# A change to a kernel

A Trainium2 kernel in raw Bass. Each change is traced through the code before it is run; then its result is given, and at the end why.

## The inputs

From the reference program:

~~~python
D_MODEL = 1024
BATCH = 1
SEQ = 128
DEPTH = 2
DEC_BATCH = 1
DEC_SEQ = 256
PAST_LEN = 128
GRID_W = 64
HEAD_DIM = 64
N_Q_HEADS = 8
N_KV_HEADS = 2
GROUP = N_Q_HEADS // N_KV_HEADS
ATT_W = N_Q_HEADS * HEAD_DIM
KV_W = N_KV_HEADS * HEAD_DIM
N_FREQ = HEAD_DIM // 4
ROPE_THETA = 10000.0
CONV_W = 512
POOL_W = 512
POOL_SIZES = (2, 4, 8, 16)
POOL_GROUPS = 4
POOL_GC = POOL_W // POOL_GROUPS
N_BRANCH = 4
BRANCH_W = 512
D_FF = -(-(8 * D_MODEL) // (3 * 256)) * 256
BLOCK = 128
WINDOW = 128
EPS = 1e-6
NEG = -1e30
kernel_name = "hybrid_diffusion_prefix_trunk_step"
_drawn_inputs = setup_inputs
def setup_inputs(seed: int = 0) -> dict:
    key = jax.random.key(seed)
    ks = jax.random.split(key, 32)
    n = lambda k, s, sc: jax.random.normal(k, s, jnp.float32) * sc
    n_in = 2 * ATT_W + 4 * KV_W + 3 * CONV_W + POOL_W + N_BRANCH * D_MODEL
    cshape = (DEC_BATCH, DEPTH, PAST_LEN, N_KV_HEADS, HEAD_DIM)
    return {
        'x_prompt': n(ks[0], (BATCH, SEQ, D_MODEL), 1.0),
        'x_sample': n(ks[1], (DEC_BATCH, DEC_SEQ, D_MODEL), 1.0),
        'cache_k_attn': n(ks[2], cshape, 1.0),
        'cache_v_attn': n(ks[3], cshape, 1.0),
        'cache_k_win': n(ks[4], cshape, 1.0),
        'cache_v_win': n(ks[5], cshape, 1.0),
        'c': n(ks[6], (DEC_BATCH, D_MODEL), 1.0),
        'c_ctx': n(ks[7], (D_MODEL,), 1.0),
        'w_mod': n(ks[8], (DEPTH, D_MODEL, 6 * D_MODEL), 0.5 * D_MODEL ** -0.5),
        'b_mod': n(ks[9], (DEPTH, 6 * D_MODEL), 0.01),
        'g_mix': 1.0 + n(ks[10], (DEPTH, D_MODEL), 0.02),
        'g_ffn': 1.0 + n(ks[11], (DEPTH, D_MODEL), 0.02),
        'w_in': n(ks[12], (DEPTH, D_MODEL, n_in), D_MODEL ** -0.5),
        'gq_attn': 1.0 + n(ks[13], (DEPTH, HEAD_DIM), 0.02),
        'gk_attn': 1.0 + n(ks[14], (DEPTH, HEAD_DIM), 0.02),
        'gq_win': 1.0 + n(ks[15], (DEPTH, HEAD_DIM), 0.02),
        'gk_win': 1.0 + n(ks[16], (DEPTH, HEAD_DIM), 0.02),
        'sink_win': n(ks[17], (DEPTH, N_Q_HEADS), 0.5),
        'conv_w': n(ks[18], (DEPTH, 3, CONV_W), 3 ** -0.5),
        'pool_w': n(ks[19], (DEPTH, POOL_GROUPS, POOL_GC, POOL_GC), POOL_GC ** -0.5),
        'pool_scale': 1.0 + n(ks[20], (DEPTH, POOL_W), 0.1),
        'w_branch': n(ks[21], (DEPTH, N_BRANCH, BRANCH_W, D_MODEL), BRANCH_W ** -0.5),
        'w_out': n(ks[22], (DEPTH, D_MODEL, D_MODEL), D_MODEL ** -0.5),
        'w_gate_up': n(ks[23], (DEPTH, D_MODEL, 2 * D_FF), D_MODEL ** -0.5),
        'w_down': n(ks[24], (DEPTH, D_FF, D_MODEL), D_FF ** -0.5),
    }
def setup_inputs(seed=0):
    import zlib
    import numpy as np
    out = dict(_drawn_inputs(seed))
    spreads = {}
    factors = {'cache_k_attn': 6.536,
     'cache_v_attn': 5.238,
     'cache_k_win': 5.266,
     'cache_v_win': 4.307,
     'b_mod': 3.164,
     'g_mix': 2.835,
     'g_ffn': 7.342,
     'gq_attn': 8.0,
     'gk_attn': 2.848,
     'gq_win': 8.0,
     'gk_win': 2.725,
     'sink_win': 8.0,
     'pool_scale': 2.87}
    for name, (base, spread) in spreads.items():
        noise = np.random.default_rng([zlib.crc32(name.encode()), seed]).standard_normal(out[name].shape)
        drawn = base * np.exp(spread * noise) if base else spread * noise
        out[name] = __import__('jax').numpy.asarray(drawn.astype(out[name].dtype))
    for name, factor in factors.items():
        out[name] = (out[name] * factor).astype(out[name].dtype)
    return out
~~~

## The kernel

This version passes the check below. Parts that the changes do not touch are left out, as marked.

~~~python
from contextlib import ExitStack
import numpy as np
import concourse.bass as bass
import concourse.mybir as mybir
P = 128
F32 = mybir.dt.float32
F32R = mybir.dt.float32r
ALU = mybir.AluOpType
ACT = mybir.ActivationFunctionType
AXX = mybir.AxisListType.X
DEPTH = 2
D = 1024
DC = D // P
T_LAT, T_CTX = 256, 128
T = T_LAT + T_CTX
TT = T // P
# ... lines 17 to 28 left out
EPS = 1e-6
# ... lines 30 to 36 left out
LOOKAHEAD = 3
RING = 4
# ... lines 39 to 41 left out
V_BMOD, V_GMIX, V_GFFN, V_CONV, V_PSC, V_GAIN = 0, 48, 56, 64, 76, 80
NV = 84
NVX = NV + 4
M_SH1, M_SC1, M_G1, M_SH2, M_SC2, M_G2 = range(0, 48, 8)
K_ID, K_PERM, K_HEAD, K_MEAN = 0, 128, 256, 258
NK_FIRST = 260
K_MASK, K_COS, K_SIN, K_EDGE = 260, 516, 772, 1028
NK = 1028 + 128
# ... lines 50 to 83 left out
def plan():
    units, slab_of = [], []
    def add(kind, indices, K, slab):
# ... lines 87 to 130 left out
    for i, at in reversed(list(enumerate((6, 7, 7, 7, 8, 9, 10, 11, 12, 13)))):
# ... lines 132 to 166 left out
    for x, at in enumerate((2, 4, 6, 8, 10, 12)):
# ... lines 168 to 181 left out
        at = base["down"] + 1 + 2 * (x - 20)
# ... lines 183 to 196 left out
def packed(arrays):
    w = np.zeros((DEPTH, S, P, SLAB), np.float32)
    for l in range(DEPTH):
        for s, what in enumerate(SLABS):
# ... lines 201 to 203 left out
            elif kind == "pair":
                rows = arrays["w_in"][l].reshape(DC, P, -1).transpose(1, 0, 2)
# ... lines 206 to 208 left out
            elif kind == "heads":
                rows = arrays["w_branch"][l, what[1]].reshape(2, 4, 64, D).transpose(0, 2, 1, 3).reshape(P, 4, D)
# ... lines 211 to 219 left out
    mod = arrays["w_mod"].reshape(DEPTH, DC, P, 24, 256).transpose(0, 3, 2, 1, 4).reshape(DEPTH, 24, P, SLAB)
# ... lines 221 to 224 left out
assert U % RING == 0 and S % RING == 0
class Signal:
    def __init__(self, sem, per_layer, before=0, step=1):
        self.sem, self.per_layer, self.before, self.step = sem, per_layer, before, step
    def __call__(self, l, k):
        return self.sem, (l * self.per_layer + (k + self.before + 1)) * self.step
class Steps:
    def __init__(self, sem, sizes, name):
        self.sem, self.sizes, self.name = sem, sizes, name
# ... lines 234 to 246 left out
def program(nc, io, sizes):
    with ExitStack() as ctx:
        base = (nc.sbuf_base + 63) // 64 * 64
        top = base
        def place(name, shape, dt=F32, at=None):
            nonlocal top
            size = (2 if dt == mybir.dt.bfloat16 else 4) * int(np.prod(shape[1:]))
            size = (size + 31) // 32 * 32
            if at is None:
                at, top = top, top + size
            place.end = at + size
            return nc.alloc_sbuf_tensor_at(name, shape, dt, offset=at)
        raw = place("raw", [P, RING, SLAB])
        w_hi = place("w_hi", [P, RING, DC * P], F32R)
        w_lo = place("w_lo", [P, RING, DC * P], F32R)
# ... lines 262 to 266 left out
        G = top
# ... lines 268 to 273 left out
        Z = G + 2 * 16 * T * 4
        merged = place("merged", [P, DC, T], at=Z)
        gate_t = place("gate_t", [P, 4, T], at=Z + DC * T * 4)
# ... lines 277 to 286 left out
        pin = place("pin", [P, 2, PL], at=Z)
        ps_a = place("ps_a", [P, PL], at=place.end)
        ps_b = place("ps_b", [P, PL], at=place.end)
        cz = place("cz", [P, ZL], at=place.end)
        cy = place("cy", [P, 2, ZL - 1], at=place.end)
        cu = place("cu", [P, 2, T], at=place.end)
        cgb = place("cgb", [P, 2, T], at=place.end)
# ... lines 294 to 299 stand in the diff
        cond_sg = place("cond_sg", [2 * DC, 2, P], at=place.end)
        start_w = place("start_w", [P, 4, SLAB], at=place.end)
        assert place.end <= Z
        q_at = top
        q_hi = place("q_hi", [P, 8, T], F32R)
        q_lo = br_lo[:, 8:16, :]
        x_sq = place("x_sq", [P, 2, T], at=q_at)
        x_acc = place("x_acc", [P, T], at=place.end)
        k_hi = place("k_hi", [P, 2, PAST + T], F32R)
        vals = place("vals", [P, 2, 1 + TT, KVW])
# ... lines 310 to 320 left out
        cond_all = place("cond_all", [P, 2, D], at=q_at + 3 * T * 4)
        mod_t = place("mod_t", [P, 2, D], at=place.end)
        unread = place("unread", [P, D], mybir.dt.bfloat16, at=place.end)
# ... lines 324 to 330 left out
        const = place("const", [P, NK])
        cond = place("cond", [P, DC, 32])
        cond_t = place("cond_t", [P, 2, 2 * DC], at=A0 + 4096)
        vec_all = place("vec_all", [P, DEPTH, NVX])
        vec = place("vec", [P, NVX])
# ... lines 336 to 340 left out
        sink = place("sink", [P, DEPTH, NQ])
        nsink = place("nsink", [P, NQ])
        st = place("st", [P, 80])
        exponent = place("exponent", [P, 1])
        mod_sums = place("mod_sums", [P, 6, 2, 2])
        dot_sums = mod_sums[:, 0, :, :]
        q_rs = place("q_rs", [P, 10, 2 * TT])
        assert top <= nc.sbuf_usable_end, (top, nc.sbuf_usable_end)
        x_ms, x_rs = st[:, 0:3], st[:, 4:7]
# ... lines 350 to 355 stand in the diff
            return ctx.enter_context(nc.psum_tensor(name, shape, F32))
        bank = psum("bank", [P, RING, 512])
        sc = psum("sc", [P, 2, 512])
        tr = psum("tr", [P, 2, 512])
        def signal(name, per_layer, before=0, step=1):
            return Signal(ctx.enter_context(nc.semaphore(name)), per_layer, before, step)
        slab_in = [signal(f"slab_in{s}", S // RING, step=32) for s in range(RING)]
        start_in = [signal(f"start_in{s}", 0, step=32) for s in range(6)]
        mod_in = [signal(f"mod_in{s}", 0, step=32) for s in range(2)]
        late_in = [signal(f"late_in{s}", 1, step=32) for s in range(4)]
        dot_in = [signal(f"dot_in{s}", 0, step=16) for s in range(2)]
        cond_in = signal("cond_in", 0, step=16)
        cond_stored = signal("cond_stored", 0, step=16)
        tail_in = [signal(f"tail_in{s}", 0, step=32) for s in range(3)]
        unit_done = signal("unit_done", U, before=RING)
        x_stat = signal("x_stat", 2)
# ... lines 372 to 389 left out
        turned = signal("turned", 0)
# ... lines 391 to 411 left out
        x_squared = signal("x_squared", 16, before=8)
        ff_tanh = signal("ff_tanh", FC)
        ff_hi = signal("ff_hi", FC)
        cond_tanh = signal("cond_tanh", 0)
        lo_ready = signal("lo_ready", U, before=8)
        vec_ready = signal("vec_ready", 1)
        x_ms_ready = signal("x_ms_ready", 2)
# ... lines 419 to 449 left out
        x_ready = signal("x_ready", 16, before=8)
        ff_prod = signal("ff_prod", FC)
        ff_split = signal("ff_split", FC)
        evicted = signal("evicted", 0)
# ... lines 454 to 458 left out
        x_summed = signal("x_summed", 14, before=7)
        pads_zeroed = signal("pads_zeroed", 2)
        merge_done = signal("merge_done", 24)
        window_sums = signal("window_sums", 4)
        pool_step = ctx.enter_context(nc.semaphore("pool_step"))
        loaded = signal("loaded", 0, step=16)
        loaded_all = signal("loaded_all", 0, step=16)
        vectors_in = signal("vectors_in", 0, step=16)
        tok_in = signal("tok_in", 0, step=16)
        past_in = signal("past_in", 1, step=16 * 2)
        vals_in = signal("vals_in", 1, step=16 * 2)
        pw_in = signal("pw_in", 1, step=16)
        kv_stored = signal("kv_stored", 1, step=16 * 4)
        y_stored = signal("y_stored", 0, step=16)
        block = ctx.enter_context(nc.Block())
        def load_vector(engine, k):
            rows = [
                (V_BMOD, 48, io["b_mod"]), (V_GMIX, 8, io["g_mix"]), (V_GFFN, 8, io["g_ffn"]),
                (V_CONV, 12, io["conv_w"]), (V_PSC, 4, io["pool_scale"]),
            ]
            if k < 5:
                r, n, src = rows[k]
                src = src.rearrange("l a (k p) -> (a k) l p", p=P) if k == 3 else src.rearrange("l (k p) -> k l p", p=P)
                engine.dma_start(vec_raw[r:r + n, :, :], src).then_inc(vectors_in.sem, 16)
            elif k < 9:
                g = k - 5
                src = io[("gq_attn", "gk_attn", "gq_win", "gk_win")[g]].unsqueeze(1).unsqueeze(0)
                engine.dma_start(vec_raw[V_GAIN + g:V_GAIN + g + 1, :, :].rearrange("a l (r c) -> a l r c", r=2),
                                 src.broadcast_to([1, DEPTH, 2, HD])).then_inc(vectors_in.sem, 16)
            else:
                src = io["sink_win"].rearrange("l h -> (l h)").unsqueeze(0)
                engine.dma_start(sink[:, :, :].rearrange("p l h -> p (l h)"), src.broadcast_to([P, DEPTH * NQ]))\
                    .then_inc(vectors_in.sem, 16)
        tail_bank = [sc[:, 0, :], sc[:, 1, :], tr[:, 1, :]]
        tail_slab = [tail_h0[:, :], tail_h1[:, :], tail_w[:, :]]
        tail_row = [next_row[:, 0, :], next_row[:, 1, :], mod_row[:, 0, :]]
        start_bank = [bank[:, 3, :], tr[:, 1, :], sc[:, 0, :], sc[:, 1, :]]
# ... lines 496 to 506 left out
        def attn_bank(i):
            n = len(attention_step(i)[1])
            return tr[:, 0, 512 - P * n:512].rearrange("p (c q) -> p c q", c=n)
# ... lines 510 to 513 left out
        late_bank = [sc[:, 0, :], sc[:, 1, :], tr[:, 1, :], bank[:, (N_F + 3) % RING, :]]
        late_w = [mod_w[:, 0, :], mod_w[:, 1, :], late_w0[:, :], late_w1[:, :]]
        late_row = [mod_row[:, 0, :], mod_row[:, 1, :], next_row[:, 0, :], next_row[:, 1, :]]
        cond_row = nc.dram_tensor("cond_row", (2, D), F32, kind="Internal").ap()
        def run_hooks(engine, l, n, it, hook, takes, mid):
# ... lines 519 to 523 left out
            if following:
                with engine.If(l < DEPTH - 1):
# ... lines 526 to 529 left out
        def load_mod(engine, w, l, at, done):
            rows = io["w_mod_pack"][l, at].rearrange("a p c -> p (a c)")
            for part in (slice(SLAB // 2, SLAB), slice(0, SLAB // 2)):
                engine.dma_start(w[:, part], rows[:, part]).then_inc(done, 16)
        def weights_of(n, to):
            u = UNITS[n]
            K, j, slot = u["K"], u["part"], u["slab"] % RING
            if u["shape"] == "pair":
                dst = to[:, n % RING, :].rearrange("p (k g c) -> p k g c", k=DC, g=2)
                return dst, raw[:, slot, :].rearrange("p (k g i c) -> p k g i c", k=DC, g=2, i=2)[:, :, :, j, :]
            dst = to[:, n % RING, 0:K * P].rearrange("p (k c) -> p k c", k=K)
            return dst, raw[:, slot, 0:K * 2 * P].rearrange("p (k c) -> p k c", k=K)[:, :, P * j:P * j + P]
        @block.sync
        def _(sp):
            def slab(l, s, it=0, per=0):
                slot = s % RING
                layer = l % DEPTH if s < 2 and not isinstance(l, int) else l
                before, wrap = (s - RING) % S, U if s < RING else 0
                sp.wait_ge(*lo_ready(l, LAST_UNIT[before] - wrap + it * (2 * per)))
                dst, done = raw[:, slot, :], slab_in[slot].sem
                half = slab_width(s) // 2
                at = bass.ds(s + it * per, 1) if per else slice(s, s + 1)
                rows = io["w_pack"][layer, at].rearrange("a p c -> p (a c)")
                for part in (slice(0, half), slice(half, 2 * half)):
                    sp.dma_start(dst[:, part], rows[:, part]).then_inc(done, 16)
# ... lines 555 to 565 stand in the diff
                g = start_group(k)
                load_mod(sp, start_slot(k), 0, slice(g, g + 1), start_in[k % 6].sem)
            sp.dma_start(const[:, NK_FIRST:], io["const"][:, NK_FIRST:]).then_inc(loaded_all.sem, 16)
            sp.wait_ge(*cond_row_ready(0, 0))
            sp.dma_start(cond_row.rearrange("c (k p) -> (c k) p", p=P), cond_sg[:, 1, :]).then_inc(cond_stored.sem, 16)
            a0, a1 = UNITS[N_AC]["slab"], UNITS[N_O]["slab"]
            f1, d0 = UNITS[N_F + 4]["slab"], UNITS[N_D]["slab"]
            assert (a1 - a0) == 16 and (d0 - f1) == 20
            stores = UNITS[N_P + 8]["slab"]
            with sp.Fori(0, DEPTH) as l:
                for s in range(2, a0):
                    if s == stores:
                        for m, name in enumerate(("attn", "win")):
# ... lines 579 to 582 left out
                            sp.dma_start(io["v_" + name][0, l].rearrange("t h c -> t (h c)"), vals[:, m, TT, :])\
                                .then_inc(kv_stored.sem, 16)
                    slab(l, s)
                with sp.Fori(0, 2) as it:
                    for s in range(a0, a0 + 8):
                        slab(l, s, it, 8)
                for s in range(a1, f1):
                    slab(l, s)
                with sp.Fori(0, 5) as it:
                    for s in range(f1, f1 + 4):
                        slab(l, s, it, 4)
                for s in range(d0, S):
                    slab(l, s)
                with sp.If(l < DEPTH - 1):
                    slab(l + 1, 0)
                    slab(l + 1, 1)
            for k in range(2 * TT):
                t, half = k // 2, slice(D // 2 * (k % 2), D // 2 * (k % 2) + D // 2)
                sp.wait_ge(*result_out[k % 2](0, t))
                to = io["y_sample"][0, P * t:P * t + P, half] if t < 2 else io["y_prompt"][0, :, half]
                sp.dma_start(to, tok[:, t, half]).then_inc(y_stored.sem, 16)
            sp.wait_ge(*kv_stored(DEPTH - 1, 0))
            sp.wait_ge(*y_stored(0, 2 * TT - 1))
        @block.tensor
        def _(pe):
            def parts(n, k):
                K = UNITS[n]["K"]
                a = slice(k * P, k * P + P)
                return w_hi[:, n % RING, a], w_lo[:, n % RING, a]
# ... lines 612 to 629 left out
            def out_bank(n):
                u = UNITS[n]
                b = (u["i"] % 4) if u["kind"] == "down" else n % RING
                return bank[:, b, 0:T]
# ... lines 634 to 654 left out
            def statistics(l, which):
                pe.wait_ge(*x_summed(l, 7 * which - 1))
                pe.wait_ge(*x_squared(l, 8 * which - 1))
                for t in range(TT):
                    part = slice(P * t, P * t + P)
                    pe.matmul(tr[:, 0, t:t + 1], x_acc[:, part], const[:, K_MEAN:K_MEAN + 1], start=True, stop=False)
                    ins = pe.matmul(tr[:, 0, t:t + 1], x_sq[:, 1, part], const[:, K_MEAN:K_MEAN + 1], start=False, stop=True)
                ins.then_inc(x_stat.sem, 1)
# ... lines 663 to 681 left out
            def hook(l, what, i, it):
                if what == "mod":
# ... lines 684 to 687 left out
                    mod_matmul(sc[:, slot, :], mod_w[:, slot, :], mod_sum.sem)
                elif what == "sel":
                    pe.wait_ge(*mod_row_ready(0, mod_index(i, it)))
                    mod_turn(sc[:, i % 2, :], mod_row[:, i % 2, :], mod_col.sem)
# ... lines 692 to 699 left out
                elif what == "rnorm":
                    pe.wait_ge(*q_rs_ready(l, i))
                    claim(0)
                    for t in range(TT):
                        for g in range(2):
                            c = 2 * t + g
                            ins = pe.matmul(tr[64 * g:64 * g + 64, 0, P * t:P * t + P],
# ... lines 707 to 709 left out
                elif what == "vt":
                    pe.wait_ge(*v_copied(l, i))
                    claim(0)
                    for t in range(TT):
                        ins = pe.transpose(tr[:, 0, P * t:P * t + P], v_t[:, i, P * t:P * t + P], ident)
                    ins.then_inc(v_turned.sem, 1)
                    reader[0] = v_ready(l, i)
                elif what == "kout":
                    pe.wait_ge(*k_ready(l, i))
                    claim(0)
                    pe.transpose(tr[:, 0, 0:P], q_mix[:, i, CTX], ident).then_inc(k_turned.sem, 1)
                    reader[0] = k_out_ready(l, i)
                elif what == "cache":
                    pe.wait_ge(*past_in(l, 0))
                    claim(0)
                    pe.transpose(tr[:, 0, 0:P], k_past[:, i, :], ident).then_inc(past_turned.sem, 1)
                    reader[0] = past_split(l, i)
                elif what == "scores":
# ... lines 728 to 734 left out
                    for n, c in enumerate(cs):
                        for r, (q_, k_) in enumerate(((q_lo, k_hi[:, m, :]), (q_hi, k_lo[m]), (q_hi, k_hi[:, m, :]))):
                            for g in range(2):
                                a = slice(64 * g, 64 * g + 64)
                                ins = pe.matmul(sc[:, g, nk * n:nk * n + nk], q_[a, 4 * m + c, P * t:P * t + P], k_[a, ks],
                                                start=r == 0, stop=r == 2)
                    ins.then_inc(scores.sem, 1)
                elif what == "probsT":
# ... lines 743 to 745 left out
                    for g in range(2):
                        for b in range(3 if attention_step(i)[2] < 2 else 2):
                            ins = pe.transpose(tr[:, g, P * b:P * b + P], prob[:, i % 2, g, P * b:P * b + P], ident)
                    ins.then_inc(probs_turned.sem, 1)
                    reader[0] = reader[1] = probs_t_ready(l, i)
                elif what == "attn":
# ... lines 752 to 758 left out
                    for n in range(len(cs)):
                        to = slice(512 - P * (len(cs) - n), 512 - P * (len(cs) - n) + P)
                        for b, v in enumerate(tiles):
                            for g in range(2):
                                ins = pe.matmul(tr[64 * g:64 * g + 64, 0, to], vals[:, m, v, 64 * g:64 * g + 64],
                                                prob_t[:, i % 2, g, b + n, :], start=b == 0, stop=v == tiles[-1])
                    ins.then_inc(attn_out.sem, 1)
                elif what == "pool":
# ... lines 767 to 769 left out
                    pe.wait_ge(*lo_ready(l, n + 4))
                    for to, at in ((LAT, 16), (CTX, 32 + T_LAT)):
                        ins = pe.matmul(bank[:, n % RING, to], pw[:, i, :], pin[:, i % 2, at:at + to.stop - to.start],
                                        start=True, stop=True)
                    ins.then_inc(pooled.sem, 1)
# ... lines 775 to 781 stand in the diff
                    pe.wait_ge(*x_ready(0, k - RING - 8))
# ... lines 783 to 811 stand in the diff
                    three_units(0, N_Q, lambda k: h_ready(0, k), range(2 * j - 2, 2 * j))
            three_units(0, N_Q, lambda k: h_ready(0, k), range(6, 8))
            with pe.Fori(0, DEPTH) as l:
                reader.clear()
                reader[1] = tail_ready(l, -1)
# ... lines 817 to 836 left out
                def late(x):
                    pe.wait_ge(*late_in[x](l, 0))
                    if x == 3:
                        pe.wait_ge(*x_ready(l, 7))
# ... lines 841 to 843 left out
                statistics(l, 1)
# ... lines 845 to 863 left out
                with pe.If(l < DEPTH - 1):
# ... lines 865 to 869 left out
                    statistics(l + 1, 0)
# ... lines 871 to 876 left out
            pe.wait_ge(*x_ready(DEPTH - 1, 15))
            for k in range(2 * TT):
                if k >= RING:
                    pe.wait_ge(*result_out[k % 2](0, (k - RING) // 2))
                for c in range(4):
                    ins = pe.transpose(bank[:, k % RING, P * c:P * c + P],
                                       x[:, 4 * (k % 2) + c, P * (k // 2):P * (k // 2) + P], ident)
                ins.then_inc(turned.sem, 1)
        @block.scalar
        def _(act):
            def split(l, n, it=0, per=0):
                u = UNITS[n]
                s = u["slab"]
                act.wait_ge(*slab_in[s % RING](l, s // RING + it * (per // 2 // RING)))
                act.wait_ge(*unit_done(l, n - RING + it * per))
                to, src = weights_of(n, w_hi)
                act.copy(to, src).then_inc(hi_ready.sem, 1)
            def post(l, n, it=0, per=0):
# ... lines 895 to 911 left out
                if kind == "norm":
# ... lines 913 to 917 left out
                    act.copy(q_raw[:, i % 3, :], ps).then_inc(q_copied.sem, 1)
                elif kind == "v":
                    act.copy(v_t[:, i, :], ps).then_inc(v_copied.sem, 1)
                elif kind == "u":
                    act.copy(cu[:, i % 2, :], ps).then_inc(conv_in.sem, 1)
                elif kind == "gb":
                    act.copy(cgb[:, i % 2, :], ps).then_inc(conv_in.sem, 1)
                elif kind == "pv":
# ... lines 926 to 930 left out
                    act.copy(pin[:, i % 2, 32 + T_LAT:32 + T], ps[:, CTX]).then_inc(pool_in.sem, 1)
                elif kind == "gate":
# ... lines 933 to 938 left out
                    act.activation(gate_t[:, i % 4, :], ps, ACT.Tanh, scale=0.5).then_inc(gate_ready.sem, 1)
                elif kind == "a":
                    act.activation(ff_t[:, i % 2, :], ps, ACT.Tanh, scale=0.5).then_inc(ff_tanh.sem, 1)
# ... lines 942 to 944 left out
            def square(l, k):
                act.wait_ge(*x_ready(l, k))
                if k % 8 == 1:
                    act.wait_ge(*x_stat(l, k // 8))
                else:
                    act.wait_ge(*x_summed(l, (k - 2) // 8 * 7 + (k - 2) % 8))
                act.activation(x_sq[:, k % 2, :], x[:, k % 8, :], ACT.Square).then_inc(x_squared.sem, 1)
            def hook(l, what, i, it):
# ... lines 953 to 962 left out
                elif what == "mod":
# ... lines 964 to 967 left out
                    act.copy(mod_row[:, i % 2, :], sc[:, i % 2, 0:2 * P]).then_inc(mod_row_ready.sem, 1)
                elif what == "cond_next":
                    act.wait_ge(*late_ready(l, 3))
                    act.dma_start(cond_all[:, :, :].rearrange("p c k -> p (c k)"),
                                  cond_row.rearrange("c k -> (c k)").unsqueeze(0).broadcast_to([P, 2 * D])).then_inc(cond_in.sem, 16)
# ... lines 973 to 978 left out
                elif what == "load_tail_next":
                    act.wait_ge(*(ff_split(l, FC - 1) if i == 2 else unit_done(l, N_D - 1)))
                    load_mod(act, tail_slab[i], (l + 1) % DEPTH, slice(DOTS // 2 + i, DOTS // 2 + i + 1),
# ... lines 982 to 985 left out
                elif what == "kout":
                    act.wait_ge(*k_turned(l, i))
                    act.copy(k_out[:, i, :], tr[:, 0, 0:P]).then_inc(k_out_ready.sem, 1)
                elif what == "cache":
                    act.wait_ge(*past_turned(l, i))
                    act.copy(k_hi[:, i, 0:PAST], tr[:, 0, 0:P]).then_inc(past_hi.sem, 1)
                elif what == "split":
                    act.wait_ge(*(k_ready(l, i) if i < 2 else q_mixed(l, i)))
                    to, src = qk_of(i)
                    act.copy(to[0], src).then_inc(qk_hi.sem, 1)
                elif what == "scores":
# ... lines 997 to 1001 left out
                    for n, c in enumerate(cs):
                        for g in range(2):
                            k, r = len(cs) * g + n, 2 * t + g
                            ins = act.activation(prob[:, i % 2, g, nk * n:nk * n + nk], sc[:, g, nk * n:nk * n + nk], ACT.Exp,
                                                 scale=q_rs[:, 2 + 4 * m + c, r:r + 1], bias=s_nm[i % 2][:, k:k + 1],
                                                 accum_out=s_sum[i % 2][:, k:k + 1])
# ... lines 1008 to 1010 left out
                elif what == "probsT":
# ... lines 1012 to 1017 left out
                    act.copy(prob_t[:, i % 2, :, 0:nb, :], tr[:, :, 0:P * nb].rearrange("p g (b q) -> p g b q", b=nb))\
                        .then_inc(probs_t_ready.sem, 1)
                elif what == "attn":
                    act.wait_ge(*attn_out(l, i))
                    act.copy(attended(br_hi, i), attn_bank(i)).then_inc(attn_hi.sem, 1)
                elif what == "conv":
                    act.wait_ge(*conv_ready(l, i))
                    act.copy(br_hi[:, i, LAT], cy[:, i % 2, 0:T_LAT])
                    act.copy(br_hi[:, i, CTX], cy[:, i % 2, T_LAT + 1:T + 1]).then_inc(conv_hi.sem, 1)
                elif what == "poolsplit":
                    act.wait_ge(*pooled(l, i))
                    n = BASE["pv"] + 8 * (i // 2) + i % 2
                    act.activation(br_hi[:, 4 + i, :], bank[:, (n + 1) % RING, 0:T], ACT.Identity,
                                   scale=vec[:, V_PSC + i:V_PSC + i + 1]).then_inc(pool_hi.sem, 1)
            def norm(l, which, start=None):
                shift = (M_SH1, M_SH2)[which]
                for d in range(DC):
# ... lines 1035 to 1041 left out
                    for c, part in enumerate((LAT, CTX)):
                        ins = act.activation(h_hi[:, d, part], nx[:, d % 4, part], ACT.Identity,
                                             scale=gain[:, which, d, c:c + 1], bias=modc[:, shift + d, c:c + 1])
                    ins.then_inc(h_hi_ready.sem, 1)
                    if which == 0 and d == 4:
                        split(l, LOOKAHEAD)
            def slot(l, n, it=0, per=0):
                if n + LOOKAHEAD >= U:
                    with act.If(l < DEPTH - 1):
                        split(l + 1, n + LOOKAHEAD - U)
                elif n:
                    split(l, n + LOOKAHEAD, it, per)
                run_hooks(act, l, n, it, hook, ("load", "mod", "cond_next", "load_next", "load_tail_next"), MID[n])
                post(l, n, it, per)
# ... lines 1056 to 1080 stand in the diff
                for n in range(0, N_AC):
                    slot(l, n)
                for it in range(2):
                    for n in range(N_AC, N_AC + 16):
                        slot(l, n, it, 16)
# ... lines 1086 to 1089 left out
                for j in range(4):
                    act.wait_ge(*late_sum(l, j))
                    act.copy(late_row[j], late_bank[j][:, 0:2 * P]).then_inc(late_row_ready.sem, 1)
# ... lines 1093 to 1100 left out
                with act.If(l < DEPTH - 1):
                    for j in range(3):
                        act.wait_ge(*tail_sum(0, j))
                        act.copy(tail_row[j], tail_bank[j][:, 0:2 * P]).then_inc(tail_row_ready.sem, 1)
                    norm(l + 1, 0)
            for k in range(1, 2 * TT, 2):
                act.wait_ge(*turned(0, 1 + DC + 2 * DEPTH + k))
                act.copy(tok[:, k // 2, D // 2:], bank[:, k % RING, :]).then_inc(result_out[1].sem, 1)
        @block.vector
        def _(dve):
            chain = Steps(dve_step, sizes, "dve")
            def split(l, n, it=0, per=0):
                dve.wait_ge(*hi_ready(l, n + it * per))
                to, src = weights_of(n, w_lo)
                hi, _ = weights_of(n, w_hi)
                dve.tensor_tensor(to, src, hi.bitcast(F32), ALU.subtract).then_inc(lo_ready.sem, 1)
            def lo_part(to, x_, hi, scale=None):
                if scale is None:
                    return dve.tensor_tensor(to, x_, hi.bitcast(F32), ALU.subtract)
                return dve.scalar_tensor_tensor(to, x_, scale, hi.bitcast(F32), ALU.mult, ALU.subtract)
            def residual(l, n, k):
                u = UNITS[n]
                b = (u["i"] % 4) if u["kind"] == "down" else n % RING
                g = (M_G1 if k < 8 else M_G2) + k % 8
                for c, part in enumerate((LAT, CTX)):
                    xs = x[:, k % 8, part]
                    ins = dve.scalar_tensor_tensor(xs, bank[:, b, part], modc[:, g, c:c + 1], xs, ALU.mult, ALU.add)
                ins.then_inc(x_ready.sem, 1)
            def before_split(l, n, it, per):
                u = UNITS[n]
                kind, i = u["kind"], u["i"]
                ps = bank[:, n % RING, 0:T]
# ... lines 1133 to 1149 left out
                elif kind == "proj":
# ... lines 1151 to 1154 left out
                    if b == 0:
                        dve.scalar_tensor_tensor(merged[:, d, :], t, 1.0, ps, ALU.add, ALU.mult).then_inc(merge_begun.sem, 1)
                    else:
                        dve.scalar_tensor_tensor(t, t, 1.0, ps, ALU.add, ALU.mult).then_inc(merge_product.sem, 1)
# ... lines 1159 to 1197 left out
            def hook(l, what, i, it):
# ... lines 1199 to 1203 left out
                elif what == "dot_next":
# ... lines 1205 to 1211 left out
                    for c, (sem, value) in enumerate((dot_first(0, j), dot_both(0, j))):
                        dve.scalar_tensor_tensor(unread[:, :], mod_t[:, i % 2, :], 1.0, cond_all[:, c, :], ALU.mult, ALU.mult,
                                                 accum_out=dot_sums[:, i % 2, c:c + 1]).then_inc(sem, 1)
# ... lines 1215 to 1225 left out
                elif what == "stat":
# ... lines 1227 to 1233 left out
                    if i < 2:
                        dve.tensor_scalar(q_ms[i % 2], ms, EPS, None, ALU.add).then_inc(q_ms_ready.sem, 1)
                    else:
                        dve.tensor_scalar(q_ms[i % 2], ms, EPS, SCALE ** -2, ALU.add, ALU.mult).then_inc(q_ms_ready.sem, 1)
# ... lines 1238 to 1248 left out
                    dve.tensor_tensor(mix[:, LAT], mix[:, LAT], q_rot[:, :], ALU.add).then_inc(q_mixed.sem, 1)
                elif what == "rnorm":
# ... lines 1251 to 1253 left out
                    dve.tensor_tensor(mix, mix, tr[:, 0, 0:T], ALU.mult).then_inc(k_ready.sem, 1)
                elif what == "cache":
                    dve.wait_ge(*past_hi(l, i))
                    lo_part(k_lo[i][:, 0:PAST], tr[:, 0, 0:P], k_hi[:, i, 0:PAST]).then_inc(past_split.sem, 1)
# ... lines 1258 to 1322 left out
                elif what == "poolsplit":
                    n = BASE["pv"] + 8 * (i // 2) + i % 2
                    dve.wait_ge(*pool_hi(l, i))
                    lo_part(br_lo[:, 4 + i, :], bank[:, (n + 1) % RING, 0:T], br_hi[:, 4 + i, :],
                            vec[:, V_PSC + i:V_PSC + i + 1]).then_inc(pool_split.sem, 1)
            def mean_square(l, which):
                dve.wait_ge(*x_stat(l, which))
                dve.tensor_scalar(x_ms, tr[:, 0, 0:TT], EPS, None, ALU.add).then_inc(x_ms_ready.sem, 1)
            def norm(l, which, start=None):
                sc_, g_ = (M_SC1, M_SC2)[which], (V_GMIX, V_GFFN)[which]
                shift, full = (M_SH1, M_SH2)[which], {}
                def gains(d, n, columns_in, k):
                    dve.wait_ge(*columns_in)
                    dve.scalar_tensor_tensor(gain[:, which, d:d + n, :], modc[:, sc_ + d:sc_ + d + n, :], 1.0,
                                             vec[:, g_ + d:g_ + d + n].unsqueeze(2).broadcast_to([P, n, 2]),
                                             ALU.add, ALU.mult).then_inc(gain_ready.sem, 1)
                    dve.wait_ge(*gain_ready(l, k))
                def normed(d):
                    if d >= 4:
                        dve.wait_ge(*h_hi_ready(l, 8 * which + d - 4))
                    dve.tensor_tensor(nx[:, d % 4, :], x[:, d, :], tr[:, 0, 0:T], ALU.mult).then_inc(x_normed.sem, 1)
                def whole(d):
                    dve.wait_ge(*x_normed(l, 8 * which + d))
                    for c, part in enumerate((LAT, CTX)):
                        ins = dve.tensor_scalar(nf[:, d % 4, part], nx[:, d % 4, part], gain[:, which, d, c:c + 1],
                                                modc[:, shift + d, c:c + 1], ALU.mult, ALU.add)
# ... lines 1349 to 1371 left out
            def slot(l, n, it=0, per=0):
# ... lines 1373 to 1375 left out
                if n + LOOKAHEAD >= U:
                    with dve.If(l < DEPTH - 1):
                        split(l + 1, n + LOOKAHEAD - U)
                elif n:
                    split(l, n + LOOKAHEAD, it, per)
                run_hooks(dve, l, n, it, hook, ("sel", "dot_next"), MID[n])
                if not first:
                    before_split(l, n, it, per)
                after_split(l, n, it, per)
            made, ff_made = {}, {}
            dve.nop().then_inc(lo_ready.sem, 8)
# ... lines 1387 to 1395 stand in the diff
            dve.wait_ge(*s)
            for c in range(2):
                dve.tensor_scalar(cond[:, :, c], cond_t[:, 0, DC * c:DC * c + DC], 0.5, None, ALU.mult)\
                    .then_inc(cond_ready.sem, 1)
# ... lines 1400 to 1412 stand in the diff
                dve.wait_ge(*vec_ready(l, 0))
                s = chain.made(dve.tensor_scalar(nsink[:, :], sink[:, bass.ds(at, 1), :].rearrange("p a v -> p (a v)"),
                                                 -1.0, None, ALU.mult))
                dve.wait_ge(*s)
            def start(j):
                for k in (2 * j, 2 * j + 1):
                    g = start_group(k)
# ... lines 1420 to 1430 stand in the diff
            with dve.Fori(0, DEPTH) as l:
                chain.enter("layer", l)
                for n in range(0, N_AC):
                    slot(l, n)
                for it in range(2):
# ... lines 1436 to 1441 left out
                mean_square(l, 1)
# ... lines 1443 to 1456 left out
                with dve.If(l < DEPTH - 1):
                    mean_square(l + 1, 0)
                    vectors(l + 1, (l + 1) % DEPTH)
                    norm(l + 1, 0)
                    split(l + 1, LOOKAHEAD)
# ... lines 1462 to 1465 left out
                chain.leave(DEPTH)
            for k in range(0, 2 * TT, 2):
                dve.wait_ge(*turned(0, 1 + DC + 2 * DEPTH + k))
                dve.tensor_copy(tok[:, k // 2, 0:D // 2], bank[:, k % RING, :]).then_inc(result_out[0].sem, 1)
        @block.gpsimd
        def _(pool):
            chain = Steps(pool_step, sizes, "pool")
            def add_square(l, k):
                if k % 8 in (0, 7):
                    return
                pool.wait_ge(*x_squared(l, k))
                if k % 8 == 1:
                    pool.tensor_tensor(x_acc[:, :], x_sq[:, 0, :], x_sq[:, 1, :], ALU.add).then_inc(x_summed.sem, 2)
                    return
                pool.wait_ge(*x_summed(l, k // 8 * 7 + k % 8 - 1))
                pool.tensor_tensor(x_acc[:, :], x_acc[:, :], x_sq[:, k % 2, :], ALU.add).then_inc(x_summed.sem, 1)
            def window(l, i):
# ... lines 1483 to 1486 left out
                s = chain.made(pool.tensor_tensor(ps_a[:, 1:PL], p[:, 0:PL - 1], p[:, 1:PL], ALU.add))
                src, dst, size, lo = ps_a, ps_b, 2, 1
                while size < w:
# ... lines 1490 to 1492 left out
                    s = chain.made(pool.tensor_tensor(dst[:, a:b], src[:, a - hf:b - hf], src[:, a + hf:b + hf], ALU.add))
                    src, dst, size, lo = dst, src, 2 * size, a
                pool.wait_ge(*s)
                edge = const[:, K_EDGE + 32 * i:K_EDGE + 32 * i + 32].rearrange("p (s e) -> p s e", e=8)
                for sq_, at, step in ((0, 16, T_LAT - 8), (1, 32 + T_LAT, T_CTX - 8)):
                    for e in range(2):
                        v = src[:, at + e * step:at + e * step + 8]
                        ins = pool.tensor_tensor(v, v, edge[:, 2 * sq_ + e, :], ALU.mult)
                ins.then_inc(window_sums.sem, 1)
            def merge(l, i, it):
# ... lines 1503 to 1505 left out
                if i >= 8:
                    pool.wait_ge(*merge_done(l, i - 8 + it * 8))
                m = merged[:, d, :]
                pool.tensor_tensor(m, m, gate_t[:, d % 4, :], ALU.add).then_inc(merge_done.sem, 1)
            def rms(l, which):
# ... lines 1511 to 1518 stand in the diff
                chain.enter("layer", l)
                pool.wait_ge(*gain_ready(l, 3))
                for m, name in enumerate(("attn", "win")):
                    pool.dma_start(k_past[:, m, :], io["cache_k_" + name][0, l].rearrange("t h c -> t (h c)"))\
                        .then_inc(past_in.sem, 16)
# ... lines 1524 to 1527 left out
                for i in range(10):
                    pool.wait_ge(*q_ms_ready(l, i))
                    pool.tensor_tensor(q_rs[:, i, :], q_ms[i % 2], exponent[:, 0:1].broadcast_to([P, 2 * TT]), ALU.pow)\
# ... lines 1531 to 1541 left out
                for k in range(8):
                    add_square(l, k)
                rms(l, 1)
                for k in range(8, 16):
                    add_square(l, k)
                with pool.If(l < DEPTH - 1):
                    rms(l + 1, 0)
                chain.leave(DEPTH)
SHAPES_OUT = {
    "y_prompt": (1, T_CTX, D), "y_sample": (1, T_LAT, D),
    "k_attn": (1, DEPTH, T_CTX, NKV, HD), "v_attn": (1, DEPTH, T_CTX, NKV, HD),
    "k_win": (1, DEPTH, T_CTX, NKV, HD), "v_win": (1, DEPTH, T_CTX, NKV, HD),
}
def build(make, shapes, sizes):
    nc = make()
    io = {n: nc.dram_tensor(f"in_{n}", s, F32, kind="ExternalInput").ap() for n, s in shapes.items()}
    io |= {n: nc.dram_tensor(f"out_{n}", s, F32, kind="ExternalOutput").ap() for n, s in SHAPES_OUT.items()}
    program(nc, io, sizes)
    return nc
def kernel(**inputs):
# ... lines 1562 to 1564 left out
    arrays["const"] = constants()
    arrays["w_pack"], arrays["w_mod_pack"] = packed(arrays)
    arrays["w_mod_t"] = np.ascontiguousarray(arrays["w_mod"].transpose(0, 2, 1)).reshape(DEPTH, 48, P, D)
# ... lines 1568 to 1575 left out
~~~

## The check

Each version is built for the chip and then run in the instruction-level simulator with its race detector on. The run must end, and the outputs must be finite and agree with the reference within bounds. A version can fail by a data race, a semaphore race, a deadlock, NaN or inf, wrong values, a read of memory that it has not written, or a refusal by the build. The simulator fills memory that was never written with NaN and refuses most reads of bytes that still belong to an earlier tile.

## Change 1, to the kernel above

~~~diff
--- before.py
+++ after.py
@@ -294,6 +294,7 @@
         assert place.end <= top, (place.end, top)
         nx = place("nx", [P, 4, T], at=Z)
         nf = place("nf", [P, 4, T], at=place.end)
+        start_sq = place("start_sq", [P, TT, D], at=Z)
         tok = place("tok", [P, TT, D], at=G)
         vec_raw = place("vec_raw", [NV, DEPTH, P], at=G + TT * D * 4)
         c_raw = place("c_raw", [2 * DC, P], at=place.end)
@@ -350,6 +351,7 @@
         q_ms = [st[:, 8 + 8 * i:14 + 8 * i] for i in range(2)]
         s_max, s_nm = st[:, 40:44], [st[:, 44 + 4 * i:48 + 4 * i] for i in range(2)]
         s_sum = [st[:, 52 + 4 * i:56 + 4 * i] for i in range(2)]
+        tok_sq = st[:, 72:72 + TT]
         s_sd, s_se, s_r = st[:, 60:64], st[:, 64:68], st[:, 68:72]
         ident = const[:, K_ID:K_ID + P]
         def psum(name, shape):
@@ -555,11 +557,11 @@
             sp.dma_start(const[:, 0:NK_FIRST], io["const"][:, 0:NK_FIRST]).then_inc(loaded.sem, 16)
             sp.dma_start(c_raw[0:DC, :], io["c"].rearrange("a (k p) -> (a k) p", p=P)).then_inc(loaded.sem, 16)
             sp.dma_start(c_raw[DC:2 * DC, :], io["c_ctx"].rearrange("(k p) -> k p", p=P)).then_inc(loaded.sem, 16)
-            for k in range(10):
+            for k in range(4):
                 load_vector(sp, k)
+            slab(0, 0)
             for k in range(8):
                 if k == 2:
-                    slab(0, 0)
                     slab(0, 1)
                 if k >= 6:
                     sp.wait_ge(*start_sum(0, k - 6))
@@ -775,7 +777,9 @@
             def after(l, n, it=0):
                 run_hooks(pe, l, n, it, hook, ("mod", "sel"), [])
             pe.nop().then_inc(unit_done.sem, RING)
+            pe.nop().then_inc(x_stat.sem, 1)
             pe.wait_ge(*loaded(0, 2))
+            pe.transpose(tr[:, 1, 0:2 * DC], c_raw[:, :], const[0:2 * DC, K_ID:K_ID + 2 * DC]).then_inc(turned.sem, 1)
             pe.wait_ge(*tok_in(0, TT - 1))
             for k in range(DC):
                 if k >= RING:
@@ -783,29 +787,28 @@
                 for t in range(TT):
                     ins = pe.transpose(bank[:, k % RING, P * t:P * t + P], tok[:, t, P * k:P * k + P], ident)
                 ins.then_inc(turned.sem, 1)
-            pe.transpose(tr[:, 1, 0:2 * DC], c_raw[:, :], const[0:2 * DC, K_ID:K_ID + 2 * DC]).then_inc(turned.sem, 1)
             pe.wait_ge(*vectors_in(0, 9))
             for l in range(DEPTH):
-                if l:
-                    pe.wait_ge(*evicted(0, 2 * l - 1))
-                pe.transpose(tr[:, 0, P * l:P * l + NV], vec_raw[:, l, :], const[0:NV, K_ID:K_ID + NV])\
-                    .then_inc(turned.sem, 1)
-                pe.wait_ge(*evicted(0, 2 * l))
-                pe.matmul(tr[:, 0, 256 + 4 * l:256 + 4 * l + 4], const[:, K_PERM:K_PERM + P],
-                          vec_all[:, l, V_GAIN:V_GAIN + 4], start=True, stop=True).then_inc(turned.sem, 1)
-            pe.wait_ge(*evicted(0, 2 * DEPTH - 1))
+                pe.transpose(sc[:, l, 0:NV], vec_raw[:, l, :], const[0:NV, K_ID:K_ID + NV]).then_inc(turned.sem, 1)
             pe.wait_ge(*cond_ready(0, 1))
+            pe.wait_ge(*x_ready(0, -1))
             for j in range(4):
                 for k in (2 * j, 2 * j + 1):
                     pe.wait_ge(*start_in[k % 6](0, k // 6))
                     if k >= 4:
                         pe.wait_ge(*start_ready(0, k - 4))
+                    if k == 2:
+                        pe.wait_ge(*evicted(0, 2 * DEPTH - 1))
                     mod_matmul(start_bank[k % 4], start_slot(k), start_sum.sem)
+                if j == 0:
+                    for l in range(DEPTH):
+                        pe.wait_ge(*evicted(0, l))
+                        pe.matmul(sc[:, l, 256:256 + 4], const[:, K_PERM:K_PERM + P],
+                                  vec_all[:, l, V_GAIN:V_GAIN + 4], start=True, stop=True).then_inc(turned.sem, 1)
                 for k in (2 * j, 2 * j + 1):
                     pe.wait_ge(*start_row_ready(0, k))
                     mod_turn(start_bank[k % 4], next_row[:, k % 2, :], start_col.sem)
                 if j == 0:
-                    statistics(0, 0)
                     broadcast(0, 0)
                     three_units(0, N_Q, lambda k: h_ready(0, k), range(2))
                 if j > 1:
@@ -1056,25 +1059,27 @@
             for t in range(TT):
                 rows = io["x_sample"][0, P * t:P * t + P, :] if t < 2 else io["x_prompt"][0]
                 act.dma_start(tok[:, t, :], rows).then_inc(tok_in.sem, 16)
-            for k in range(DC):
-                if k == 4:
-                    act.wait_ge(*turned(0, DC))
-                    act.activation(cond_t[:, 0, :], tr[:, 1, 0:2 * DC], ACT.Tanh, scale=0.5).then_inc(cond_tanh.sem, 1)
-                    act.copy(cond_t[:, 1, :], tr[:, 1, 0:2 * DC]).then_inc(cond_tanh.sem, 1)
-                    act.activation(cond_sg[:, 0, :], c_raw[:, :], ACT.Tanh, scale=0.5).then_inc(cond_tanh.sem, 1)
-                act.wait_ge(*x_ready(0, k - 8))
-                if k >= 2:
-                    act.wait_ge(*x_summed(0, k - 2 - 7))
-                act.activation(x_sq[:, k % 2, :], x[:, k, :], ACT.Square).then_inc(x_squared.sem, 1)
+            for k in range(4, 10):
+                load_vector(act, k)
+            act.wait_ge(*turned(0, 0))
+            act.activation(cond_t[:, 0, :], tr[:, 1, 0:2 * DC], ACT.Tanh, scale=0.5).then_inc(cond_tanh.sem, 1)
+            act.copy(cond_t[:, 1, :], tr[:, 1, 0:2 * DC]).then_inc(cond_tanh.sem, 1)
+            act.activation(cond_sg[:, 0, :], c_raw[:, :], ACT.Tanh, scale=0.5).then_inc(cond_tanh.sem, 1)
+            for t in range(TT):
+                act.wait_ge(*tok_in(0, t))
+                ins = act.activation(start_sq[:, t, :], tok[:, t, :], ACT.Square, scale=D ** -0.5,
+                                     accum_out=tok_sq[:, t:t + 1])
+            ins.then_inc(x_squared.sem, 8)
             def start(j):
                 for k in (2 * j, 2 * j + 1):
                     act.wait_ge(*start_sum(0, k))
                     if k >= 2:
                         act.wait_ge(*start_col(0, k - 2))
                     act.copy(next_row[:, k % 2, :], start_bank[k % 4][:, 0:2 * P]).then_inc(start_row_ready.sem, 1)
+            split(0, 0)
+            split(0, 1)
             start(0)
-            for n in range(LOOKAHEAD):
-                split(0, n)
+            split(0, 2)
             norm(0, 0, start)
             act.wait_ge(*cond_stored(0, 0))
             with act.Fori(0, DEPTH) as l:
@@ -1387,9 +1392,6 @@
             dve.nop().then_inc(dot_both.sem, 1)
             dve.nop().then_inc(dot_ready.sem, 1)
             dve.nop().then_inc(tail_ready.sem, 3)
-            for k in range(DC):
-                dve.wait_ge(*turned(0, k))
-                dve.tensor_copy(x[:, k, :], bank[:, k % RING, 0:T]).then_inc(x_ready.sem, 1)
             s = chain.made(dve.memset(cond[:, :, :], 0.0))
             dve.wait_ge(*cond_tanh(0, 1))
             s = chain.made(dve.scalar_tensor_tensor(cond_t[:, 0, :], cond_t[:, 0, :], 1.0, cond_t[:, 1, :], ALU.add, ALU.mult))
@@ -1400,13 +1402,12 @@
             dve.wait_ge(*cond_tanh(0, 2))
             dve.scalar_tensor_tensor(cond_sg[:, 1, :], cond_sg[:, 0, :], 1.0, c_raw[:, :], ALU.add, ALU.mult)\
                 .then_inc(cond_row_ready.sem, 1)
+            for k in range(DC):
+                dve.wait_ge(*turned(0, 1 + k))
+                dve.tensor_copy(x[:, k, :], bank[:, k % RING, 0:T]).then_inc(x_ready.sem, 1)
             for l in range(DEPTH):
-                dve.wait_ge(*turned(0, 1 + DC + 2 * l))
-                dve.tensor_copy(vec_all[:, l, 0:NV], tr[:, 0, P * l:P * l + NV]).then_inc(evicted.sem, 1)
-                dve.wait_ge(*turned(0, 2 + DC + 2 * l))
-                dve.tensor_copy(vec_all[:, l, NV:NVX], tr[:, 0, 256 + 4 * l:256 + 4 * l + 4]).then_inc(evicted.sem, 1)
-            dve.wait_ge(*evicted(0, 2 * DEPTH - 1))
-            dve.wait_ge(*vectors_in(0, 9))
+                dve.wait_ge(*turned(0, 1 + DC + l))
+                dve.tensor_copy(vec_all[:, l, 0:NV], sc[:, l, 0:NV]).then_inc(evicted.sem, 1)
             def vectors(l, at):
                 dve.tensor_copy(vec[:, :], vec_all[:, bass.ds(at, 1), :].rearrange("p a v -> p (a v)"))\
                     .then_inc(vec_ready.sem, 1)
@@ -1420,11 +1421,18 @@
                     dve.wait_ge(*start_col(0, k))
                     mod_columns(slice(2 * g, 2 * g + 2), start_bank[k % 4], 2 + k % 4, vec_all[:, 0, 2 * g:2 * g + 2],
                                 start_added(0, k), start_ready.sem)
+            dve.wait_ge(*x_squared(0, -1))
+            dve.tensor_scalar(x_ms, tok_sq, EPS, None, ALU.add).then_inc(x_ms_ready.sem, 1)
+            split(0, 0)
+            split(0, 1)
+            for l in range(DEPTH):
+                dve.wait_ge(*turned(0, 1 + DC + DEPTH + l))
+                dve.tensor_copy(vec_all[:, l, NV:NVX], sc[:, l, 256:256 + 4]).then_inc(evicted.sem, 1)
+            dve.wait_ge(*evicted(0, 2 * DEPTH - 1))
+            dve.wait_ge(*vectors_in(0, 9))
             vectors(0, 0)
             start(0)
-            mean_square(0, 0)
-            for n in range(LOOKAHEAD):
-                split(0, n)
+            split(0, 2)
             norm(0, 0, start)
             split(0, LOOKAHEAD)
             dve.wait_ge(*loaded_all(0, 0))
@@ -1511,8 +1519,7 @@
                 pool.wait_ge(*x_ms_ready(l, which))
                 pool.tensor_tensor(x_rs, x_ms, exponent[:, 0:1].broadcast_to([P, TT]), ALU.pow).then_inc(x_rs_ready.sem, 1)
             pool.wait_ge(*chain.made(pool.memset(exponent[:, :], -0.5)))
-            for k in range(DC):
-                add_square(0, k - 8)
+            pool.nop().then_inc(x_summed.sem, 7)
             rms(0, 0)
             pool.wait_ge(*loaded_all(0, 0))
             with pool.Fori(0, DEPTH) as l:
~~~

### Trace

1. Hunks in order.
- Hunk 1 adds `start_sq` [P, 3, 1024] at `Z`.
- Hunk 2 adds `tok_sq = st[:, 72:75]`.
- Hunk 3 has SP load vectors 0..3 only and puts `slab(0, 0)` before the start loads.
- Hunk 4 (PE) adds an `x_stat` nop and moves the `c_raw` transpose first.
- Hunk 5 sends the vector transposes to `sc[:, l, 0:NV]`, puts the K_PERM matmuls inside j == 0, adds waits on `x_ready` and `evicted`, and drops `statistics(0, 0)`.
- Hunk 6 (ACT) adds vector loads 4..9, moves the cond activations, squares `tok` per t with `accum_out`, and reorders the splits.
- Hunks 7 to 9 (DVE) move the `x` copies, the evictions, the splits and the mean.
- Hunk 10 (Pool) replaces the squares' sums by a nop of 7 on `x_summed`.

2. Do the `turned` counts still name the right instruction? The `c_raw` transpose is index 0, the `x` transposes are 1..8, the vector transposes 9 and 10, the K_PERM matmuls 11 and 12. ACT waits on `turned(0, 0)`. DVE waits on `turned(0, 1 + k)` (1..8), `1 + DC + l` (9, 10) and `1 + DC + DEPTH + l` (11, 12). The total is 13, equal to the old 8 + 1 + 4, so the tail's `1 + DC + 2 * DEPTH + k` is unmoved.

3. Are the other preloads balanced?
- `x_stat` receives 1, which is what `statistics(0, 0)` gave.
- `x_squared` has `before=8`; `then_inc(x_squared.sem, 8)` reaches `x_squared(0, -1)` = 8.
- `x_summed` has `before=7` and receives 7.
- `x_ready(0, -1)` is 8, reached by the eight copies.
- `x_ms_ready` receives one from the new `tensor_scalar`, as `mean_square(0, 0)` gave.
- `evicted` reaches 4: two vector copies, then two gain copies.
All agree.

4. Is the value right? `Square` with `scale=D ** -0.5` gives x²/1024, summed along 1024 features, one token per partition and one column per t. That is the mean square in the same [P, 3] layout as `x_ms`, and EPS is added once. The accumulator output stands in SBUF and is fp32. `st` columns 72..74 lie past `s_r` (68:72) and inside 80.

5. Does `start_sq` overwrite anything live? It spans 3 * 1024 * 4 = 12288 bytes from `Z`. `nx` is 4 * 384 * 4 = 6144 bytes and `nf` another 6144, so the two cover exactly those bytes. The start weights and rows are used while `norm(0, 0, start)` writes `nx` and `nf`, so those buffers cannot sit there. DVE writes `nx` only after `dve.wait_ge(*x_squared(0, -1))`, which follows the third square on ACT's FIFO. Nothing reads `start_sq`.

6. Is a PSUM bank shared without order?
- `start_bank[1]` is `tr[:, 1]`, read by ACT for `cond_t`. PE waits `cond_ready(0, 1)`, which DVE raises only after `cond_tanh(0, 1)` = 2, that is after both reads.
- `start_bank[0]` is `bank[:, 3]`; `x_ready(0, -1)` covers its copies.
- `start_bank[2]` and `[3]` are `sc` 0 and 1. PE waits `evicted(0, 3)` at k == 2.
- Each K_PERM matmul into `sc[:, l]` waits `evicted(0, l)`, so DVE's read of that bank is over and `vec_all`'s gain columns are written.

7. Can these waits form a circle? PE runs k = 0 and 1, then the gain matmuls, needing `evicted` 1 and 2, which DVE gives before any start step. DVE then needs `x_squared` and `hi_ready` for units 0 and 1. ACT does both before `start(0)`, needing `tok_in` and slab 0, and SP issues slab 0 ahead of the start loads. If unit 1 or 2 needs slab 1, that follows start loads 0 and 1, before any wait on `start_sum`. PE's `mod_turn` needs `start_row_ready` from ACT's `start(0)`, whose inputs are k = 0 and 1, already issued. No circle shows.

8. The vectors now come from two queues onto `vectors_in`. PE and DVE both wait `vectors_in(0, 9)` = 160, the full total of ten DMAs, so the arrival order does not matter.

9. Does the same hold for `tok_in`? It is one semaphore: `tok_in = signal("tok_in", 0, step=16)`. ACT issues three DMAs back to back, `act.dma_start(tok[:, t, :], rows).then_inc(tok_in.sem, 16)`, with no wait between them. Before the change, the printed wait on it was PE's `tok_in(0, TT - 1)` = 48, the whole sum. The new loop has:
`act.wait_ge(*tok_in(0, t))`
For t = 0 the value is 16, for t = 1 it is 32, for t = 2 it is 48.

10. Can 16 be met without DMA 0? By the Trainium skill's page "DMA: Bandwidth & Descriptors", each DMA's 16 increments come from engines finishing independently, completion is not FIFO per issuing engine, and with two DMAs in flight on one semaphore a wait for 16·(k+1) may pass before DMA k has landed. Here 10 increments of DMA 0 and 6 of DMA 1 make 16. ACT then reads `tok[:, 0, :]` while some partitions are still unwritten. At t = 1, 32 may likewise include increments of DMA 2.

11. Does something else order ACT's first square behind all three loads? Before the loop ACT waits `turned(0, 0)`. That is the `c_raw` transpose, which PE now issues after `loaded(0, 2)` and before `pe.wait_ge(*tok_in(0, TT - 1))`. So it implies nothing about `tok`. Had the transpose stayed last, `turned` would have carried the full wait; the move of hunk 4 took that away. The intervening cond activations only read `tr[:, 1]` and `c_raw`. The partial waits of 16 and 32 are thus the only guards for t = 0 and t = 1.

12. Are other prefix waits printed? `slab_in` has one semaphore per slot with 32 for both halves, and slot reuse is behind `lo_ready`; `start_in` is per slot; `loaded` waits for its full three, and the edge constants use a separate `loaded_all`. The partial wait is peculiar to the new loop.

13. Weighing: counts, values, overlays, banks and the order of engines all close. What remains is the wait for 16, and then 32, on a semaphore that three unordered DMAs raise. It is a wait different increments can meet, present on every build whatever the timing. The consequent read of `tok` behind it is a data race of the same cause, but the ambiguous wait is met first. The forecast is a semaphore race at ACT's `tok_in(0, t)`.

Verdict before the run: it fails with a semaphore race (chance of passing: 9 in 100).

### Result

The version failed with a semaphore race.

~~~text
SemaphoreRace: Activation (I-6162) waits for semaphore $221 tok_in >= 16, which can be met by Activation (I-6148) (incremented it to 16) and also by Activation (I-6150) (incremented it to 48): on hardware the wait may pass after either.
~~~

## Trying a fix

Steps 9 to 11 found it: ACT's wait for 16 on `tok_in` ($221) can be met through I-6148 (count 16) or I-6150 (count 48). A repair must await all 48 before the first square; one full wait suffices, without further semaphores.

~~~diff
--- before.py
+++ after.py
@@ -1066,6 +1066,6 @@
             act.copy(cond_t[:, 1, :], tr[:, 1, 0:2 * DC]).then_inc(cond_tanh.sem, 1)
             act.activation(cond_sg[:, 0, :], c_raw[:, :], ACT.Tanh, scale=0.5).then_inc(cond_tanh.sem, 1)
+            act.wait_ge(*tok_in(0, TT - 1))
             for t in range(TT):
-                act.wait_ge(*tok_in(0, t))
                 ins = act.activation(start_sq[:, t, :], tok[:, t, :], ACT.Square, scale=D ** -0.5,
                                      accum_out=tok_sq[:, t:t + 1])
~~~

Only the full 48 now releases the squares, the value PE already awaits, so the partial waits and the early reads of `tok` both go. No count or byte of space changes, and the wait depends only on DMAs issued earlier, so no circle arises. The remaining risk is a fault that the race hid: an overlay at `Z` or `st`, or a bank handed over in left-out lines. The printed waits cover what can be checked. Chance of passing: 83 in 100.

The patched version passed the check.

The run confirms that waiting for the full 48 removes the race; the patched version was not run on a chip. The patch cures the fault but adds more order than needed: squares 0 and 1 can no longer begin before the last load lands, so that overlap is given up. "A repair must await all 48 before the first square" is too strict: one semaphore per DMA, each awaited at 16, would also supply the order.

## Why change 1 failed

The deciding rule is on the Trainium skill's page "DMA: Bandwidth & Descriptors": with transfers in flight together on one semaphore, a wait for 16·(k+1) may pass before DMA k has landed, as a shared one passed early on trn2. A semaphore each, or a wait for their full sum, avoids this. Before the change the printed wait was PE's `tok_in(0, TT - 1)`, the full sum, which no order of completion can falsify. On a chip, ACT could square stale rows of `tok` and spoil `tok_sq`; that harm was not run.

The trace in hindsight. The trace's forecast was right, and steps 9 to 11 decided it. Recounted: `turned` totals 1 + 8 + 2 + 2 = 13, `vectors_in(0, 9)` is 160, and `start_sq` is 12288 bytes, as are `nx` and `nf` together. Step 5 placed the start rows by inference, because part of the layout is left out, and step 7 hedged on which units need slab 1. The patched version keeps that overlay and the rest of the order of waits, so the simulator met no fault in them; it settles nothing about the chip.

To carry over. When a change adds waits for part of a semaphore's total, check whether several DMAs in flight increment it: a particular transfer is shown to have landed by the full sum, by a semaphore for each DMA, or by a wait whose uncounted increments are ordered after the wait or after the increments that it counts. When an instruction is moved ahead of a wait, check which later waits on it relied on that order.
